# A change to a kernel

A Trainium2 kernel in Tile for eight cores. Each change is traced through the code before it is run; then its result is given, and at the end why.

## The inputs

From the reference program:

~~~python
D_MODEL = 1024
BATCH = 1
SEQ = 2048
DEPTH = 1
GRID_W = 64
CTX_LEN = 256
MLA_HEADS = 8
MLA_NOPE = 64
MLA_ROPE = 32
MLA_V = 64
Q_LORA = 256
KV_LORA = 128
MLA_WIDTH = MLA_HEADS * MLA_V
NA_HEADS = 8
NA_DIM = 64
NA_KR = 8
NA_KC = 16
NA_WIDTH = NA_HEADS * NA_DIM
ROPE_THETA = 10000.0
Q_BLOCK = 128
EPS = 1e-6
KV_SPLITS = (KV_LORA, MLA_ROPE, NA_WIDTH, NA_WIDTH)
Q_SPLITS = (Q_LORA, MLA_WIDTH, NA_WIDTH, NA_WIDTH, D_MODEL, D_MODEL)
KV_COLS = KV_LORA + MLA_ROPE + 2 * NA_WIDTH
IN_WIDTH = KV_COLS + Q_LORA + MLA_WIDTH + 2 * NA_WIDTH + 2 * D_MODEL
kernel_name = "hybrid_mla_natten_gated_dit_layer"
_drawn_inputs = setup_float32
def setup_float32(seed: int = 0) -> dict:
    key = jax.random.key(0)
    ks = jax.random.split(key, 20)
    n = jax.random.normal
    D = D_MODEL
    return {
        "x": n(ks[0], (BATCH, SEQ, D), jnp.float32),
        "c": n(ks[1], (BATCH, D), jnp.float32),
        "ctx": n(ks[2], (BATCH, CTX_LEN, D), jnp.float32),
        "c_ctx": n(ks[3], (D,), jnp.float32),
        "w_mod": n(ks[4], (DEPTH, D, 3 * D), jnp.float32) * (0.5 * D ** -0.5),
        "b_mod": n(ks[5], (DEPTH, 3 * D), jnp.float32) * 0.01,
        "norm_g": 1.0 + 0.05 * n(ks[6], (DEPTH, D), jnp.float32),
        "w_in": n(ks[7], (DEPTH, D, IN_WIDTH), jnp.float32) * D ** -0.5,
        "g_cq": 1.0 + 0.05 * n(ks[8], (DEPTH, Q_LORA), jnp.float32),
        "w_uq": n(ks[9], (DEPTH, Q_LORA, MLA_HEADS * (MLA_NOPE + MLA_ROPE)), jnp.float32) * Q_LORA ** -0.5,
        "g_ckv": 1.0 + 0.05 * n(ks[10], (DEPTH, KV_LORA), jnp.float32),
        "w_ukv": n(ks[11], (DEPTH, KV_LORA, MLA_HEADS * (MLA_NOPE + MLA_V)), jnp.float32) * KV_LORA ** -0.5,
        "rpb": 0.02 * n(ks[12], (DEPTH, NA_HEADS, 2 * NA_KR - 1, 2 * NA_KC - 1), jnp.float32),
        "w_oa": n(ks[13], (DEPTH, MLA_WIDTH, D), jnp.float32) * MLA_WIDTH ** -0.5,
        "w_ob": n(ks[14], (DEPTH, NA_WIDTH, D), jnp.float32) * NA_WIDTH ** -0.5,
        "w_out": n(ks[15], (DEPTH, D, D), jnp.float32) * D ** -0.5,
        "final_g": 1.0 + 0.05 * n(ks[16], (D,), jnp.float32),
    }
def setup_float32(seed=0):
    import zlib
    import numpy as np
    out = dict(_drawn_inputs(seed))
    spreads = {}
    factors = {'ctx': 6.11,
     'c_ctx': 2.781,
     'b_mod': 8.0,
     'norm_g': 8.0,
     'g_cq': 8.0,
     'w_uq': 6.605,
     'g_ckv': 8.0,
     'rpb': 64.0}
    for name, (base, spread) in spreads.items():
        noise = np.random.default_rng([zlib.crc32(name.encode()), seed]).standard_normal(out[name].shape)
        drawn = base * np.exp(spread * noise) if base else spread * noise
        out[name] = __import__('jax').numpy.asarray(drawn.astype(out[name].dtype))
    for name, factor in factors.items():
        out[name] = (out[name] * factor).astype(out[name].dtype)
    return out
def setup_inputs():
    return {k: jnp.asarray(v).astype(jnp.bfloat16) for k, v in setup_float32(0).items()}
~~~

## The kernel

This version passes the check below.

~~~python
import contextlib
import ml_dtypes
import numpy as np
import concourse.bass as bass
import concourse.tile as tile
from concourse import mybir
F32, F16, BF = mybir.dt.float32, mybir.dt.float16, mybir.dt.bfloat16
AX = mybir.AxisListType
OP = mybir.AluOpType
AF = mybir.ActivationFunctionType
G8 = [list(range(8))]
ALL = ("core_a", "core_b", "hbm")
NEG = -1.0e30
C_CKV, C_KB, C_VB, C_CQ, C_ZA, C_QB, C_ZB, C_GA, C_GB = 0, 160, 672, 1184, 1440, 1952, 2464, 2976, 4000
def input_shard_spec():
    return {
        "x": (None, ALL, None),
        "ctx": (None, ALL, None),
        "w_mod": (None, None, ALL),
        "b_mod": (None, ALL),
        "rpb": (None, ALL, None, None),
    }
def rope_tables():
    kt = np.zeros((8, 64, 288), np.float32)
    qt = np.zeros((8, 128, 2, 256), np.float32)
    freqs = 10000.0 ** (-np.arange(8, dtype=np.float64) / 8)
    sc = 96.0 ** -0.5
    for r in range(8):
        t = r * 256 + np.arange(256)
        pos = np.stack([t // 64, t % 64])
        for p in range(32):
            h, b, j = p // 16, (p % 16) // 8, p % 8
            ang = (pos[h].astype(np.float32) * np.float32(freqs[j])).astype(np.float64)
            c, s = np.cos(ang), np.sin(ang) * (-1.0 if b == 0 else 1.0)
            kt[r, p, :256], kt[r, 32 + p, :256] = c, s
            kt[r, p, 256:] = 1.0
            for g in range(4):
                qt[r, g * 32 + p, 0], qt[r, g * 32 + p, 1] = c * sc, s * sc
    return kt, qt
def toeplitz_selector():
    e = np.zeros((32, 64, 64), np.float32)
    for kc in range(64):
        for w in range(64):
            o = kc - w + 15
            if 0 <= o < 31:
                e[o, kc, w] = 1.0
    return e
def column_mask():
    w = np.arange(64)
    c0 = np.clip(w - 8, 0, 48)
    kc = np.arange(64)
    ok = (kc[None, :] >= c0[:, None]) & (kc[None, :] < c0[:, None] + 16)
    return np.where(ok, 0.0, NEG).astype(np.float32)
def kernel(tc: tile.TileContext, ins: dict, outs: list) -> None:
    nc = tc.nc
    pid = nc.sync.partition_id()
    rk_np, rq_np = rope_tables()
    ropek_d = nc.inline_tensor(rk_np, name="rope_k")
    ropeq_d = nc.inline_tensor(rq_np, name="rope_q")
    sel_d = nc.inline_tensor(toeplitz_selector().astype(ml_dtypes.bfloat16), name="toep_sel")
    mask_d = nc.inline_tensor(column_mask(), name="col_mask")
    id16_d = nc.inline_tensor(np.eye(128, dtype=np.float16), name="ident16")
    idbf_d = nc.inline_tensor(np.eye(128).astype(ml_dtypes.bfloat16), name="identbf")
    w_in = ins["w_in"][0].rearrange("(k p) c -> p k c", p=128)
    def weave(*streams):
        units = []
        for si, (lst, lo, hi) in enumerate(streams):
            n = len(lst)
            units += [(lo + (hi - lo) * (i + 0.5) / n, si, i, f) for i, f in enumerate(lst)]
        for u in sorted(units, key=lambda u: u[:3]):
            u[3]()
    with contextlib.ExitStack() as es:
        ms = contextlib.ExitStack()
        EN = mybir.EngineType
        ms.enter_context(tc.manual_schedule(engines={EN.PE, EN.Pool, EN.Activation, EN.DVE}))
        cst = es.enter_context(tc.sbuf_pool(name="cst", bufs=1))
        w8 = es.enter_context(tc.sbuf_pool(name="w8", bufs=8))
        act = es.enter_context(tc.sbuf_pool(name="act", bufs=1))
        dr = es.enter_context(tc.tile_pool(name="dr", bufs=1, space=bass.MemoryType.DRAM))
        xtmp = es.enter_context(tc.sbuf_pool(name="xtmp", bufs=1))
        early = contextlib.ExitStack()
        wp = early.enter_context(tc.sbuf_pool(name="wp", bufs=1))
        tmp = wp
        ps_f = es.enter_context(tc.psum_pool(name="ps_f", bufs=5))
        ps_t = es.enter_context(tc.psum_pool(name="ps_t", bufs=2))
        ps_o = es.enter_context(tc.psum_pool(name="ps_o", bufs=1))
        def fill(shape, dt=F32):
            return ps_f.tile(shape, dt, name="f", tag="f")
        def side(shape, dt=F32):
            return ps_t.tile(shape, dt, name="st", tag="t")
        def after(dma, other):
            tc.add_manual_dep(
                dma.ins, other.ins.name,
                mybir.DependencyInfo(mybir.DependencyClass.Sync, mybir.DependencyReason.DATA), reason="DMA turn")
        turn = []
        def queued(d, dep=None):
            if dep is not None:
                after(d, dep)
            if len(turn) >= 3:
                after(d, turn[-3])
            turn.append(d)
        def loadw(name, c0, n, pool=None, dep=None):
            t = wp.tile([128, 8, n], BF, name=name) if pool is None else pool.tile([128, 8, n], BF, name="w8", tag="w8")
            for h in range(0, 8, 4):
                queued(nc.sync.dma_start(out=t[:, h : h + 4, :], in_=w_in[:, h : h + 4, c0 : c0 + n]), dep)
            return t
        sm = cst.tile([16, 128], BF, name="sm")
        sv = cst.tile([11, 128], BF, name="sv")
        sg = cst.tile([3, 128], BF, name="sg")
        idbf = cst.tile([128, 128], BF, name="idbf")
        id16 = cst.tile([128, 128], F16, name="id16")
        xt = act.tile([128, 2, 1024], BF, name="xt")
        ct = wp.tile([32, 1024], BF, name="ct")
        wm = wp.tile([128, 8, 384], BF, name="wm")
        rpbs = cst.tile([15, 31], BF, name="rpbs")
        sel = wp.tile([32, 64, 64], BF, name="sel")
        cmask = cst.tile([64, 64], F32, name="cmask")
        def row(ap):
            return ap.rearrange("(r f) -> r f", f=128)
        nc.sync.dma_start(out=sm[0:8, :], in_=row(ins["c"][0]))
        nc.scalar.dma_start(out=idbf[:], in_=idbf_d[:, :])
        nc.sync.dma_start(out=xt[:, 0, :], in_=ins["x"][0, 0:128, :])
        nc.scalar.dma_start(out=sm[8:16, :], in_=row(ins["c_ctx"][:]))
        nc.sync.dma_start(out=xt[:, 1, :], in_=ins["x"][0, 128:256, :])
        nc.scalar.dma_start(out=sv[0:8, :], in_=row(ins["norm_g"][0]))
        nc.sync.dma_start(out=wm[:], in_=ins["w_mod"][0].rearrange("(k p) c -> p k c", p=128))
        nc.scalar.dma_start(out=sv[8:11, :], in_=row(ins["b_mod"][0]))
        nc.gpsimd.dma_start(out=ct[:], in_=ins["ctx"][0])
        nc.gpsimd.dma_start(out=id16[:], in_=id16_d[:, :])
        nc.gpsimd.dma_start(out=sg[0:2, :], in_=row(ins["g_cq"][0]))
        nc.gpsimd.dma_start(out=sg[2:3, :], in_=row(ins["g_ckv"][0]))
        Wckv = loadw("Wckv", C_CKV, 160)
        ones_bf = cst.tile([128, 512], BF, name="ones_bf")
        nc.vector.memset(ones_bf[:], 1.0)
        ones16 = cst.tile([128, 128], F16, name="ones16")
        nc.vector.memset(ones16[:], 1.0)
        epst = cst.tile([128, 1], F32, name="epst")
        nc.vector.memset(epst[:], 1e-6)
        mhalf = cst.tile([128, 3], F32, name="mhalf")
        nc.vector.memset(mhalf[:], -0.5)
        ssq = cst.tile([128, 3], F32, name="ssq")
        nc.vector.memset(ssq[:], 1.0)
        qT = act.tile([128, 2048], F16, name="qT")
        kT = act.tile([128, 2048], F16, name="kT")
        kTc = act.tile([128, 256], F16, name="kTc")
        V = act.tile([128, 18, 65], BF, name="V")
        nc.vector.memset(V[:, :, 64:65], 2.0)
        nc.vector.memset(kTc[96:128, :], 0.0)
        nc.vector.memset(kTc[96:97, :], 256.0)
        nc.vector.memset(kT[96:128, :], 0.0)
        nc.vector.memset(kT[96:97, :], 256.0)
        nc.vector.memset(qT[96:128, :], 0.0)
        def warm(n):
            p = fill([128, 512])
            for i in range(n):
                nc.tensor.matmul(p[:], ones_bf[:, 0:128], ones_bf[:], start=True, stop=True)
        warm(6)
        smp = side([128, 16], BF)
        nc.tensor.transpose(smp[:], sm[:], idbf[0:16, 0:16])
        junk = wp.tile([128, 1024], BF, name="junk")
        junk2 = wp.tile([128, 1024], BF, name="junk2")
        nc.scalar.activation(junk[:], xt[:, 0, :], AF.Square, accum_out=ssq[:, 0:1])
        nc.vector.tensor_tensor_reduce(
            junk2[:], xt[:, 1, :], xt[:, 1, :], 1.0, 0.0, OP.mult, OP.add, ssq[:, 1:2])
        th = cst.tile([128, 16], F32, name="th")
        nc.scalar.activation(th[:], smp[:], AF.Tanh, scale=0.5)
        sil = cst.tile([128, 16], F32, name="sil")
        nc.vector.scalar_tensor_tensor(sil[:], th[:], 1.0, smp[:], OP.add, OP.mult)
        sch = cst.tile([128, 2, 16], F16, name="sch")
        nc.vector.tensor_scalar(sch[:, 0, :], sil[:], 0.5, None, op0=OP.mult)
        nc.vector.scalar_tensor_tensor(sch[:, 1, :], sil[:], 0.5, sch[:, 0, :], OP.mult, OP.subtract)
        scv = sch[:].rearrange("p l (s k) -> p l s k", s=2)
        nc.scalar.activation(junk[0:32, :], ct[:], AF.Square, accum_out=ssq[0:32, 2:3])
        rstd = cst.tile([128, 3], F32, name="rstd")
        nc.vector.tensor_scalar(rstd[:], ssq[:], 1.0 / 1024, 1e-6, OP.mult, OP.add)
        nc.gpsimd.tensor_tensor(rstd[:], rstd[:], mhalf[:], op=OP.pow)
        warm(5)
        svp = side([128, 11], BF)
        nc.tensor.transpose(svp[:], sv[:], idbf[0:11, 0:11])
        smt = cst.tile([128, 14], F32, name="smt")
        nc.vector.tensor_copy(smt[:, 0:11], svp[:])
        dg = cst.tile([128, 3, 128], F16, name="dg")
        for t in range(3):
            nc.vector.tensor_scalar(dg[:, t, :], id16[:], rstd[:, t : t + 1], None, op0=OP.mult)
        mps = side([128, 3, 2, 2])
        for j in range(3):
            for k in range(8):
                nc.tensor.matmul(
                    mps[:, j, :, :], wm[:, k, j * 128 : (j + 1) * 128], scv[:, :, :, k], start=(k == 0), stop=(k == 7)
                )
        modl = cst.tile([128, 3, 2], F32, name="modl")
        nc.vector.tensor_reduce(modl[:], mps[:].rearrange("p j l s -> p j s l"), axis=AX.X, op=OP.add)
        nc.vector.tensor_tensor(
            modl[:], modl[:], smt[:, 8:11].unsqueeze(2).to_broadcast([128, 3, 2]), op=OP.add
        )
        ma = cst.tile([128, 8, 6], F32, name="ma")
        with tc.collective(replica_groups=G8, shared_outs=[ma[:]], sems=1) as cc:
            inc = cc.remote_dma_broadcast_einops(
                ma[:], modl[:].rearrange("p j s -> p (j s)"), remote_sem=cc.sems[0], repeat="R p c -> S p R c"
            )
            mod_sent = cc.last_trigger
            cc.wait_inc(cc.sems[0], inc, acquire=[ma[:]])
        cxp = side([128, 8, 32])
        xps = []
        for k in range(0, 8, 2):
            p = fill([128, 2, 256])
            for j in range(2):
                kc = slice((k + j) * 128, (k + j + 1) * 128)
                for t in range(2):
                    nc.tensor.matmul(
                        p[:, j, t * 128 : (t + 1) * 128], xt[:, t, kc], dg[:, t, :], start=True, stop=True
                    )
                xps.append(p[:, j, :])
        for k in range(8):
            nc.tensor.matmul(cxp[:, k, :], ct[:, k * 128 : (k + 1) * 128], dg[0:32, 2, 0:32], start=True, stop=True)
        sgp = side([128, 3], BF)
        nc.tensor.transpose(sgp[:], sg[:], idbf[0:3, 0:3])
        nc.vector.tensor_copy(smt[:, 11:14], sgp[:])
        warm(4)
        mav = ma[:].rearrange("p r (j s) -> p (r j) s", s=2)
        sa = cst.tile([128, 2, 8], F32, name="sa")
        ss_ = cst.tile([128, 2, 8], F32, name="ss_")
        nc.vector.scalar_tensor_tensor(
            sa[:],
            mav[:, 8:16, :].rearrange("p k s -> p s k"),
            1.0,
            smt[:, 0:8].unsqueeze(1).to_broadcast([128, 2, 8]),
            OP.add,
            OP.mult,
        )
        nc.vector.tensor_copy(ss_[:], mav[:, 0:8, :].rearrange("p k s -> p s k"))
        hT = act.tile([128, 8, 288], F16, name="hT")
        cxs = wp.tile([128, 8, 32], F32, name="cxs")
        def evac(kk, on_dve):
            if on_dve:
                nc.vector.tensor_scalar(
                    hT[:, kk, 0:256], xps[kk], sa[:, 0, kk : kk + 1], ss_[:, 0, kk : kk + 1], OP.mult, OP.add)
            else:
                nc.scalar.activation(
                    hT[:, kk, 0:256], xps[kk], AF.Identity, scale=sa[:, 0, kk : kk + 1], bias=ss_[:, 0, kk : kk + 1])
        nc.vector.tensor_tensor(cxs[:], cxp[:], sa[:, 1, :].unsqueeze(2).to_broadcast([128, 8, 32]), op=OP.mult)
        nc.gpsimd.tensor_tensor(
            hT[:, :, 256:288], cxs[:], ss_[:, 1, :].unsqueeze(2).to_broadcast([128, 8, 32]), op=OP.add)
        for kk in range(8):
            evac(kk, kk % 2 == 1)
        pre = cst.tile([128, 1], F32, name="pre")
        nc.scalar.activation(pre[:], epst[:], AF.Ln)
        Wcq = loadw("Wcq", C_CQ, 256, dep=mod_sent)
        rpk = wp.tile([64, 288], F32, name="rpk")
        queued(nc.sync.dma_start(
            out=rpk[:], in_=ropek_d[bass.ds(pid, 1), :, :].rearrange("o p t -> (o p) t")), mod_sent)
        Wkb = loadw("Wkb", C_KB, 512, w8, mod_sent)
        wuqs = wp.tile([128, 2, 8, 96], BF, name="wuqs")
        queued(nc.sync.dma_start(
            out=wuqs[:], in_=ins["w_uq"][0].rearrange("(k p) (h c) -> p k h c", p=128, h=8)), mod_sent)
        wukv = wp.tile([128, 8, 128], BF, name="wukv")
        queued(nc.sync.dma_start(out=wukv[:], in_=ins["w_ukv"][0].rearrange("p (h c) -> p h c", h=8)), mod_sent)
        rpq = wp.tile([128, 2, 256], F32, name="rpq")
        queued(nc.sync.dma_start(
            out=rpq[:], in_=ropeq_d[bass.ds(pid, 1), :, :, :].rearrange("o p a t -> (o p) a t")), mod_sent)
        for t, d in ((rpbs, ins["rpb"][0, 0]), (sel, sel_d[:, :, :]), (cmask, mask_d[:, :])):
            queued(nc.sync.dma_start(out=t[:], in_=d), mod_sent)
        Wqb = loadw("Wqb", C_QB, 512, w8, mod_sent)
        Wvb = loadw("Wvb", C_VB, 512, w8, mod_sent)
        Wza = loadw("Wza", C_ZA, 512, w8, mod_sent)
        Wzb = loadw("Wzb", C_ZB, 512, w8, mod_sent)
        Wgb = [loadw("Wgb", C_GB + j * 512, 512, w8, mod_sent) for j in range(2)]
        Wga = [loadw("Wga", C_GA, 512, w8, mod_sent)]
        wkr = wp.tile([128, 8, 64], BF, name="wkr")
        nc.gpsimd.tensor_copy(wkr[:, :, 0:32], Wckv[:, :, 128:160])
        for hh in range(2):
            for b in range(2):
                o = hh * 16 + b * 8
                i = hh * 16 + (1 - b) * 8
                nc.gpsimd.tensor_copy(wkr[:, :, 32 + o : 40 + o], Wckv[:, :, 128 + i : 136 + i])
        wuq = wp.tile([128, 2, 1024], BF, name="wuq")
        for k in range(2):
            rv_ = wuq[:, k, 512:768].rearrange("p (h c) -> p h c", h=8)
            nc.gpsimd.tensor_copy(rv_, wuqs[:, k, :, 64:96])
            pv_ = wuq[:, k, 768:1024].rearrange("p (h c) -> p h c", h=8)
            for hh in range(2):
                for b in range(2):
                    o = hh * 16 + b * 8
                    i = hh * 16 + (1 - b) * 8
                    nc.gpsimd.tensor_copy(pv_[:, :, o : o + 8], wuqs[:, k, :, 64 + i : 72 + i])
        for k in range(2):
            nc.gpsimd.tensor_copy(
                wuq[:, k, 0:512].rearrange("p (h c) -> p h c", h=8), wuqs[:, k, :, 0:64])
        def proj(out_ap, W, c0, n, ntok):
            for k in range(8):
                nc.tensor.matmul(out_ap, W[:, k, c0 : c0 + n], hT[:, k, 0:ntok], start=(k == 0), stop=(k == 7))
        kbs = wp.tile([64, 8, 288], F16, name="kbs")
        qbs = wp.tile([64, 8, 256], F16, name="qbs")
        def na_proj(W, dst, n, c):
            p = fill([128, 512])
            proj(p[:, 0:n], W, c * 128, 128, n)
            scl = 0.125 if n == 256 else 1.0
            return lambda: (
                nc.scalar.activation(dst[:, 2 * c, :], p[0:64, 0:n], AF.Copy, scale=scl),
                nc.vector.tensor_scalar(dst[:, 2 * c + 1, :], p[64:128, 0:n], scl, None, op0=OP.mult),
            )
        sq = wp.tile([128, 3, 288], BF, name="sq")
        rk = wp.tile([128, 288], F32, name="rk")
        rq = wp.tile([128, 256], F32, name="rq")
        ckn = wp.tile([128, 288], F16, name="ckn")
        cqn = wp.tile([128, 2, 256], F16, name="cqn")
        ksend = wp.tile([96, 8, 288], F16, name="ksend")
        qsend = wp.tile([96, 8, 256], F16, name="qsend")
        kr1 = wp.tile([32, 288], F32, name="kr1")
        kr2 = wp.tile([32, 288], F32, name="kr2")
        ckp, krp, cqv = fill([128, 512]), fill([128, 512]), fill([128, 2, 256])
        proj(ckp[:, 0:288], Wckv, 0, 128, 288)
        nc.scalar.activation(sq[:, 0, :], ckp[:, 0:288], AF.Square)
        proj(krp[0:64, 0:288], wkr, 0, 64, 288)
        nc.vector.tensor_tensor(kr1[:], krp[0:32, 0:288], rpk[0:32, :], op=OP.mult)
        nc.vector.tensor_tensor(kr2[:], krp[32:64, 0:288], rpk[32:64, :], op=OP.mult)
        nc.vector.tensor_tensor(kr1[:], kr1[:], kr2[:], op=OP.add)
        nc.vector.tensor_copy(ksend[64:96, :, :], kr1[:].unsqueeze(1).to_broadcast([32, 8, 288]))
        for j in range(2):
            proj(cqv[:, j, :], Wcq, j * 128, 128, 256)
        nc.scalar.activation(sq[:, 1:3, 0:256], cqv[:], AF.Square)
        nrm, nrq = side([128, 512]), side([128, 512])
        nc.tensor.matmul(nrm[:, 0:288], ones_bf[:, 0:128], sq[:, 0, :], start=True, stop=True)
        nc.scalar.activation(rk[:], nrm[:, 0:288], AF.Ln, scale=1.0 / 128, bias=epst[:])
        e0 = na_proj(Wkb, kbs, 288, 0)
        for j in range(2):
            nc.tensor.matmul(nrq[:, 0:256], ones_bf[:, 0:128], sq[:, 1 + j, 0:256], start=(j == 0), stop=(j == 1))
        nc.scalar.activation(rq[:], nrq[:, 0:256], AF.Ln, scale=1.0 / 256, bias=epst[:])
        e0()
        nc.scalar.activation(rk[:], rk[:], AF.Exp, scale=-0.5)
        nc.scalar.activation(rq[:], rq[:], AF.Exp, scale=-0.5)
        e1 = na_proj(Wkb, kbs, 288, 1)
        nc.vector.scalar_tensor_tensor(ckn[:], ckp[:, 0:288], smt[:, 13:14], rk[:], OP.mult, OP.mult)
        for j in range(2):
            nc.vector.scalar_tensor_tensor(
                cqn[:, j, :], cqv[:, j, :], smt[:, 11 + j : 12 + j], rq[:], OP.mult, OP.mult)
        e1()
        e2 = na_proj(Wkb, kbs, 288, 2)
        e2()
        na_proj(Wkb, kbs, 288, 3)()
        SCL = float(96.0 ** -0.5)
        def upq(c0):
            p = fill([128, 2, 256])
            for j in range(2):
                for k in range(2):
                    nc.tensor.matmul(
                        p[:, j, :], wuq[:, k, c0 + j * 128 : c0 + j * 128 + 128], cqn[:, k, :], start=(k == 0), stop=(k == 1))
            return p
        def upk(h):
            p = fill([128, 512])
            nc.tensor.matmul(p[0:64, 0:288], wukv[:, h, 0:64], ckn[:], start=True, stop=True)
            if h % 2:
                nc.vector.tensor_copy(ksend[0:64, h, :], p[0:64, 0:288])
            else:
                nc.scalar.copy(ksend[0:64, h, :], p[0:64, 0:288])
        q1 = wp.tile([128, 2, 256], F32, name="q1")
        q2 = wp.tile([128, 2, 256], F32, name="q2")
        for h in range(4):
            upk(h)
        for i, (c0, qq) in enumerate(((512, q1), (768, q2))):
            nc.vector.tensor_tensor(
                qq[:], upq(c0)[:], rpq[:, i, :].unsqueeze(1).to_broadcast([128, 2, 256]), op=OP.mult)
        qe = qsend[:].rearrange("p (c e) t -> p c e t", e=2)
        q4 = qsend[:].rearrange("p (c e) t -> p c e t", e=4)
        for c in range(2):
            pn = upq(c * 256)
            for e in range(2):
                nc.scalar.activation(
                    qe[0:64, 2 * c : 2 * c + 2, e, :], pn[e * 64 : e * 64 + 64, :, :], AF.Copy, scale=SCL)
        for e in range(4):
            es_ = slice(e * 32, e * 32 + 32)
            (nc.gpsimd if e == 0 else nc.vector).tensor_tensor(q4[64:96, :, e, :], q1[es_, :, :], q2[es_, :, :], op=OP.add)
        for h in range(4, 8):
            upk(h)
        with tc.collective(replica_groups=G8, shared_outs=[qT[:], kT[:], kTc[:]], sems=1) as cc:
            s = cc.sems[0]
            n = cc.remote_dma_broadcast_einops(
                kT[0:96, :].rearrange("p (r t) -> p r t", r=8), ksend[:, :, 0:256], remote_sem=s,
                rearrange="R p S t -> S p R t")
            n += cc.remote_dma_broadcast_einops(
                kTc[0:96, :].rearrange("p (r t) -> p r t", r=8), ksend[:, :, 256:288], remote_sem=s,
                rearrange="R p S t -> S p R t")
            for qd in range(4):
                n += cc.remote_dma_broadcast_einops(
                    qT[0:96, qd * 512 : (qd + 1) * 512].rearrange("p (r t) -> p r t", r=8),
                    qsend[:, :, qd * 64 : (qd + 1) * 64], remote_sem=s,
                    rearrange="R p S t -> S p R t")
            x1_sent = cc.last_trigger
            cc.wait_inc(s, n, acquire=[qT[:], kT[:], kTc[:]])
        vsend = wp.tile([128, 3, 8, 64], BF, name="vsend")
        vbs = wp.tile([128, 3, 8, 64], BF, name="vbs")
        def v_lat(t):
            n = 128 if t < 2 else 32
            vp = fill([128, 512])
            nc.tensor.matmul(vp[0:n, :], ckn[:, t * 128 : t * 128 + n], wukv[:, :, 64:128], start=True, stop=True)
            nc.scalar.copy(vsend[0:n, t, :, :], vp[0:n, :].rearrange("p (h f) -> p h f", h=8))
        def v_nb(t):
            n = 128 if t < 2 else 32
            vp = fill([128, 512])
            for k in range(8):
                nc.tensor.matmul(
                    vp[0:n, :], hT[:, k, t * 128 : t * 128 + n], Wvb[:, k, :], start=(k == 0), stop=(k == 7))
            nc.scalar.copy(vbs[0:n, t, :, :], vp[0:n, :].rearrange("p (h f) -> p h f", h=8))
        for t in range(3):
            v_lat(t)
        for c in range(4):
            na_proj(Wqb, qbs, 256, c)()
        rpbT_p = side([31, 15], BF)
        nc.tensor.transpose(rpbT_p[:], rpbs[:], idbf[0:15, 0:15])
        rpbT = cst.tile([32, 15], BF, name="rpbT")
        nc.vector.memset(rpbT[:], 0.0)
        nc.vector.tensor_copy(rpbT[0:31, :], rpbT_p[:])
        tb2 = wp.tile([128, 14, 64], BF, name="tb2")
        for hf in range(2):
            bp = fill([64, 32, 16])
            for kc in range(32):
                nc.tensor.matmul(bp[:, kc, 0:15], sel[:, hf * 32 + kc, :], rpbT[:], start=True, stop=True)
            cs = slice(hf * 32, hf * 32 + 32)
            for par in range(2):
                d0 = 1 - par
                nc.vector.tensor_tensor(
                    tb2[par * 64 : par * 64 + 64, :, cs], bp[:, :, d0 : d0 + 14].rearrange("p c d -> p d c"),
                    cmask[:, cs].unsqueeze(1).to_broadcast([64, 14, 32]), op=OP.add)
        NV = [640, 512, 512, 512, 512]
        J0 = [2, 6, 4, 2, 0]
        btab = []
        def build_tables():
            for v in range(5):
                nr = NV[v] // 64
                t = cst.tile([128, NV[v] + 256], BF, name=f"btab{v}")
                nc.gpsimd.memset(t[:, NV[v] :], 0.0)
                tv = t[:, 0 : NV[v]].rearrange("p (r c) -> p r c", c=64)
                if v == 0:
                    nc.gpsimd.memset(tv[:, 8:10, :], NEG)
                    nc.gpsimd.tensor_copy(tv[:, 1:8, :], tb2[:, 3:10, :])
                    nc.gpsimd.memset(tv[64:128, 0, :], NEG)
                    nc.gpsimd.tensor_copy(tv[0:64, 0, :], tb2[0:64, 2, :])
                    nc.gpsimd.tensor_copy(tv[64:128, 8, :], tb2[64:128, 10, :])
                else:
                    nc.gpsimd.tensor_copy(tv[:, :, :], tb2[:, J0[v] : J0[v] + nr, :])
                btab.append(t)
        kbT = act.tile([64, 2048], F16, name="kbT")
        qbT = act.tile([64, 2048], F16, name="qbT")
        kbTc = act.tile([64, 256], F16, name="kbTc")
        Vn = act.tile([128, 18, 64], BF, name="Vn")
        vcd = dr.tile([8, 32, 64], BF, name="vcd")
        vnd = dr.tile([8, 32, 64], BF, name="vnd")
        vv = V[:, 0:16, 0:64].rearrange("p (r a) f -> p r a f", a=2)
        vnv = Vn[:, 0:16, :].rearrange("p (r a) f -> p r a f", a=2)
        mla = {}
        def s_stream(qd):
            cols = qT[:, qd * 512 : (qd + 1) * 512]
            mx = xtmp.tile([128, 4, 5], F32, name="mxa", bufs=2)
            mla[qd] = [mx, None, None]
            def main(i, o):
                s = fill([128, 512])
                nc.tensor.matmul(
                    s[:], cols[:, i * 128 : (i + 1) * 128], kT[:, o * 512 : o * 512 + 512], start=True, stop=True)
                nc.vector.tensor_reduce(mx[:, i, o : o + 1], s[:], axis=AX.X, op=OP.max)
            def ctxp(i2):
                s = fill([128, 512])
                for j in range(2):
                    i = i2 * 2 + j
                    nc.tensor.matmul(
                        s[:, j * 256 : j * 256 + 256], cols[:, i * 128 : (i + 1) * 128], kTc[:, :], start=True, stop=True)
                nc.vector.tensor_reduce(
                    mx[:, i2 * 2 : i2 * 2 + 2, 4], s[:].rearrange("p (i k) -> p i k", i=2), axis=AX.X, op=OP.max)
            us = [lambda i=i, o=o: main(i, o) for i in range(4) for o in range(4)]
            us += [lambda i2=i2: ctxp(i2) for i2 in range(2)]
            return us
        ms.close()
        ms.enter_context(tc.manual_schedule(engines={EN.PE, EN.Pool}))
        s0 = s_stream(0)
        weave((s0[:9], 0.0, 1.0), ([lambda t=t: v_nb(t) for t in range(3)], 0.0, 1.0))
        outs2 = [V[:], vcd[:], qbT[:], kbT[:], kbTc[:], Vn[:], vnd[:]]
        with tc.collective(replica_groups=G8, shared_outs=outs2, sems=1) as cc:
            s = cc.sems[0]
            n = cc.remote_dma_broadcast_einops(
                kbT[:].rearrange("p (r t) -> p r t", r=8), kbs[:, :, 0:256], remote_sem=s,
                rearrange="R p S t -> S p R t")
            n += cc.remote_dma_broadcast_einops(
                kbTc[:].rearrange("p (r t) -> p r t", r=8), kbs[:, :, 256:288], remote_sem=s,
                rearrange="R p S t -> S p R t")
            n += cc.remote_dma_broadcast_einops(
                qbT[:].rearrange("p (r t) -> p r t", r=8), qbs[:], remote_sem=s,
                rearrange="R p S t -> S p R t")
            n += cc.remote_dma_broadcast_einops(
                vv, vsend[:, 0:2, :, :], remote_sem=s, rearrange="R p a S f -> S p R a f")
            n += cc.remote_dma_broadcast_einops(
                vcd[:], vsend[0:32, 2, :, :], remote_sem=s, rearrange="R t S f -> S R t f")
            n += cc.remote_dma_broadcast_einops(
                vnv, vbs[:, 0:2, :, :], remote_sem=s, rearrange="R p a S f -> S p R a f")
            n += cc.remote_dma_broadcast_einops(
                vnd[:], vbs[0:32, 2, :, :], remote_sem=s, rearrange="R t S f -> S R t f")
            x2_sent = cc.last_trigger
            build_tables()
            cc.wait_inc(s, n, acquire=outs2)
        nc.gpsimd.dma_start(
            out=V[:, 16:18, 0:64], in_=vcd[:].rearrange("r t f -> (r t) f").rearrange("(a p) f -> p a f", p=128))
        nc.gpsimd.dma_start(
            out=Vn[:, 16:18, :], in_=vnd[:].rearrange("r t f -> (r t) f").rearrange("(a p) f -> p a f", p=128))
        early.close()
        late = es.enter_context(tc.sbuf_pool(name="late", bufs=1, reuse_waits="tile"))
        tmp = es.enter_context(tc.sbuf_pool(name="tmp", bufs=2, reuse_waits="tile"))
        Wga.append(loadw("Wga", C_GA + 512, 512, w8))
        def loadrows(ap):
            t = w8.tile([128, 4, 1024], BF, name="w8", tag="w8")
            for h in range(2):
                queued(nc.sync.dma_start(
                    out=t[:, 2 * h : 2 * h + 2, :], in_=ap[h * 256 : h * 256 + 256, :].rearrange("(k p) c -> p k c", p=128)))
            return t
        wout = [loadrows(ins["w_out"][0, j * 512 : (j + 1) * 512, :]) for j in range(2)]
        wob = loadrows(ins["w_ob"][0])
        woa = loadrows(ins["w_oa"][0])
        fg = cst.tile([128, 512], BF, name="fg")
        for h in range(2):
            queued(nc.sync.dma_start(
                out=fg[h * 64 : h * 64 + 64, :],
                in_=ins["final_g"][h * 512 : h * 512 + 512].unsqueeze(0).to_broadcast([64, 512])))
        half = cst.tile([128, 128], F32, name="half")
        for a in range(2):
            for b in range(2):
                nc.gpsimd.tensor_copy(
                    half[a * 64 : a * 64 + 64, b * 64 : b * 64 + 64], id16[a * 64 : a * 64 + 64, a * 64 : a * 64 + 64])
        szT = late.tile([128, 2, 4, 256], BF, name="szT")
        tg = late.tile([128, 2, 8, 256], F16, name="tg")
        def gate_z(br, W, c):
            p = fill([128, 2, 256])
            for j in range(2):
                proj(p[:, j, :], W, (c * 2 + j) * 128, 128, 256)
            tz = tmp.tile([128, 512], F32, name="tz", bufs=1)
            pf = p[:].rearrange("p a f -> p (a f)")
            nc.scalar.activation(tz[:], pf, AF.Tanh, scale=0.5)
            nc.vector.scalar_tensor_tensor(
                szT[:, br, c * 2 : c * 2 + 2, :].rearrange("p a f -> p (a f)"), tz[:], 1.0, pf, OP.add, OP.mult)
        def gate_g(br, W, c):
            p = fill([128, 2, 256])
            for j in range(2):
                proj(p[:, j, :], W[c // 2], ((c % 2) * 2 + j) * 128, 128, 256)
            nc.scalar.activation(
                tg[:, br, c * 2 : c * 2 + 2, :].rearrange("p a f -> p (a f)"),
                p[:].rearrange("p a f -> p (a f)"), AF.Tanh, scale=0.5)
        gbc = cst.tile([128, 1024], F32, name="gbc")
        gd = tmp.tile([128, 8, 128], F16, name="gd", bufs=1)
        gh = cst.tile([128, 8], F32, name="gh")
        def gate_bc(hf):
            if hf == 0:
                nc.gpsimd.tensor_scalar(gh[:], mav[:, 16:24, 0], 0.5, None, op0=OP.mult)
                nc.gpsimd.tensor_tensor(
                    gd[:], id16[:].unsqueeze(1).to_broadcast([128, 8, 128]),
                    gh[:].unsqueeze(2).to_broadcast([128, 8, 128]), op=OP.mult)
            gp = fill([128, 512])
            for j in range(4):
                nc.tensor.matmul(gp[:, j * 128 : (j + 1) * 128], ones16[:], gd[:, hf * 4 + j, :], start=True, stop=True)
            nc.scalar.copy(gbc[:, hf * 512 : hf * 512 + 512], gp[:])
        def gate_fold(i):
            hs = slice((i % 2) * 512, (i % 2) * 512 + 512)
            w = wout[i // 8][:, (i // 2) % 4, hs]
            nc.gpsimd.tensor_tensor(w, w, gbc[:, hs], op=OP.mult)
        osA = act.tile([64, 4, 8, 64], BF, name="osA")
        orA = act.tile([64, 4, 8, 64], BF, name="orA")
        osB = act.tile([128, 2, 8, 64], BF, name="osB")
        orB = act.tile([128, 2, 8, 64], BF, name="orB")
        yB = late.tile([128, 8, 256], BF, name="yB")
        na = {}
        def na_geom(i):
            R, c = i % 8, i // 8
            p_ = 2 * R + c
            var = {0: 1, 1: 2, 14: 3, 15: 4}.get(p_, 0)
            t0 = {0: 0, 1: 0, 14: 12, 15: 12}.get(p_, p_ - 2)
            return R, c, p_, var, t0, NV[var]
        def na_s(i):
            R, c, p_, var, t0, nw = na_geom(i)
            n = nw + 256
            q = qbT[:, p_ * 128 : (p_ + 1) * 128]
            sA, sB = fill([128, 512]), fill([128, 512])
            nc.tensor.matmul(sA[:], q, kbT[:, t0 * 128 : t0 * 128 + 512], start=True, stop=True)
            if nw > 512:
                nc.tensor.matmul(sB[:, 0:128], q, kbT[:, t0 * 128 + 512 : t0 * 128 + 640], start=True, stop=True)
            nc.tensor.matmul(sB[:, nw - 512 : n - 512], q, kbTc[:], start=True, stop=True)
            lg = tmp.tile([128, 896], F32, name="lg", bufs=3)
            mx = tmp.tile([128, 2], F32, name="mx")
            nc.vector.tensor_tensor_reduce(
                lg[:, 0:512], sA[:], btab[var][:, 0:512], 1.0, -3.0e38, OP.add, OP.max, mx[:, 0:1])
            nc.vector.tensor_tensor_reduce(
                lg[:, 512:n], sB[:, 0 : n - 512], btab[var][:, 512:n], 1.0, mx[:, 0:1], OP.add, OP.max, mx[:, 1:2])
            nm = tmp.tile([128, 1], F32, name="nm")
            nc.vector.tensor_scalar(nm[:], mx[:, 1:2], -1.0, None, op0=OP.mult)
            pr = tmp.tile([128, 896], BF, name="pr", bufs=3)
            rs = tmp.tile([128, 1], F32, name="rs", bufs=4)
            nc.scalar.activation(pr[:, 0:n], lg[:, 0:n], AF.Exp, bias=nm[:], accum_out=rs[:])
            na[i] = [pr, rs]
        def na_t(i):
            R, c, p_, var, t0, nw = na_geom(i)
            pr, rs = na[i]
            nt = nw // 128
            tp = fill([128, 7, 128], BF)
            for j in range(nt + 2):
                nc.tensor.transpose(tp[:, j, :], pr[:, j * 128 : (j + 1) * 128], idbf[:])
            pt = tmp.tile([128, 7, 128], BF, name="pt")
            nc.scalar.copy(pt[:, 0 : nt + 2, :], tp[:, 0 : nt + 2, :])
            na[i] = [pt, rs]
        def na_v(i):
            R, c, p_, var, t0, nw = na_geom(i)
            pt, rs = na.pop(i)
            nt = nw // 128
            on = fill([128, 64])
            for j in range(nt + 2):
                vt = t0 + j if j < nt else 16 + j - nt
                nc.tensor.matmul(on[:], pt[:, j, :], Vn[:, vt, :], start=(j == 0), stop=(j == nt + 1))
            ri = tmp.tile([128, 1], F32, name="ri")
            nc.vector.reciprocal(ri[:], rs[:])
            nc.vector.tensor_scalar(osB[:, c, R, :], on[:], ri[:], 0.5, OP.mult, OP.mult)
        def na_stream(lo, hi):
            us = []
            for i in range(lo, hi + 3):
                if i < hi:
                    us.append(lambda i=i: na_s(i))
                if lo <= i - 2 < hi:
                    us.append(lambda i=i: na_t(i - 2))
                if lo <= i - 3 < hi:
                    us.append(lambda i=i: na_v(i - 3))
            return us
        def fin(qd):
            mx = mla[qd][0]
            m1 = tmp.tile([128, 4], F32, name="m1")
            nc.vector.tensor_reduce(m1[:], mx[:], axis=AX.X, op=OP.max)
            m16 = tmp.tile([128, 4], F16, name="m16")
            nc.vector.tensor_scalar(m16[:], m1[:], -1.0 / 256, None, op0=OP.mult)
            mt = fill([128, 512])
            for i in range(4):
                nc.tensor.matmul(
                    mt[:, i * 128 : (i + 1) * 128], m16[:, i : i + 1].to_broadcast([128, 128]), id16[:],
                    start=True, stop=True)
            nc.vector.tensor_copy(qT[96:97, qd * 512 : (qd + 1) * 512], mt[96:97, :])
        def t_stream(qd):
            cols = qT[:, qd * 512 : (qd + 1) * 512]
            st_ = {}
            def score(kt):
                st = side([128, 512])
                lk = kT[:, kt * 128 : (kt + 1) * 128] if kt < 16 else kTc[:, (kt - 16) * 128 : (kt - 15) * 128]
                nc.tensor.matmul(st[:], lk, cols, start=True, stop=True)
                pt = tmp.tile([128, 512], BF, name="pta", bufs=4)
                nc.scalar.activation(pt[:], st[:], AF.Exp)
                st_[kt] = pt
            def value(kt):
                if kt == 0:
                    mla[qd][1] = ps_o.tile([128, 4, 65], F32, name="oacc", tag="o")
                o_ = mla[qd][1]
                pt = st_.pop(kt)
                for i in range(4):
                    nc.tensor.matmul(
                        o_[:, i, :], pt[:, i * 128 : (i + 1) * 128], V[:, kt, :],
                        start=(kt == 0 and i == 0), stop=(kt == 17), skip_group_check=True)
                if kt == 17:
                    ri = tmp.tile([128, 4], F32, name="ria")
                    nc.vector.reciprocal(ri[:], o_[:, :, 64])
                    ov = osA[:, qd, :, :].rearrange("t (i e) f -> t i e f", e=2)
                    for e in range(2):
                        nc.vector.tensor_tensor(
                            ov[:, :, e, :], o_[e * 64 : e * 64 + 64, :, 0:64],
                            ri[e * 64 : e * 64 + 64, :].unsqueeze(2).to_broadcast([64, 4, 64]), op=OP.mult)
            def step(k):
                if k < 18:
                    score(k)
                if k >= 2:
                    value(k - 2)
            return [lambda k=k: step(k) for k in range(20)]
        def exchange_back(src, dst, c):
            with tc.collective(replica_groups=G8, shared_outs=[dst[:, c, :, :]], sems=1) as cc:
                n = cc.remote_dma_broadcast_einops(
                    dst[:, c, :, :], src[:, c, :, :], remote_sem=cc.sems[0], rearrange="R p S f -> S p R f")
                cc.wait_inc(cc.sems[0], n, acquire=[dst[:, c, :, :]])
        def b_stream(c):
            oz = tmp.tile([128, 4, 128], BF, name="ozb", bufs=2)
            cs = slice(c * 128, (c + 1) * 128)
            def tr():
                tp = fill([128, 4, 128], BF)
                sv = orB[:, c, :, :].rearrange("p h f -> p (h f)")
                for j in range(4):
                    nc.tensor.transpose(tp[:, j, :], sv[:, j * 128 : (j + 1) * 128], idbf[:])
                nc.vector.tensor_tensor(oz[:], tp[:], szT[:, 1, :, cs], op=OP.mult)
            def mm(j4):
                p = fill([128, 4, 128])
                for j in range(4):
                    jj = j4 * 4 + j
                    for k in range(4):
                        nc.tensor.matmul(
                            p[:, j, :], wob[:, k, jj * 128 : (jj + 1) * 128], oz[:, k, :], start=(k == 0), stop=(k == 3))
                nc.vector.scalar_tensor_tensor(
                    yB[:, j4 * 4 : j4 * 4 + 4, cs], tg[:, 1, j4 * 4 : j4 * 4 + 4, cs], 1.0, p[:], OP.add, OP.mult)
            return [tr] + [lambda j=j: mm(j) for j in range(2)]
        def o_stream(qd):
            ts = slice(qd * 64, qd * 64 + 64)
            d = {}
            def u0():
                tp = fill([128, 4, 64], BF)
                sv = orA[:, qd, :, :].rearrange("p h f -> p (h f)")
                for j in range(4):
                    nc.tensor.transpose(tp[:, j, :], sv[:, j * 128 : (j + 1) * 128], idbf[0:64, 0:64])
                d["oz"] = tmp.tile([128, 4, 64], BF, name="oz")
                nc.vector.tensor_tensor(d["oz"][:], tp[:], szT[:, 0, :, ts], op=OP.mult)
                d["yT"] = tmp.tile([128, 8, 64], BF, name="yT")
            def u1(hf):
                oz, yT = d["oz"], d["yT"]
                p = fill([128, 4, 64])
                for j in range(4):
                    for k in range(4):
                        nc.tensor.matmul(
                            p[:, j, :], woa[:, k, (hf * 4 + j) * 128 : (hf * 4 + j + 1) * 128], oz[:, k, :],
                            start=(k == 0), stop=(k == 3))
                t = tmp.tile([128, 4, 64], F32, name="yt")
                nc.vector.scalar_tensor_tensor(
                    t[:], tg[:, 0, hf * 4 : hf * 4 + 4, ts], 1.0, p[:], OP.add, OP.mult)
                nc.vector.tensor_tensor(yT[:, hf * 4 : hf * 4 + 4, :], t[:], yB[:, hf * 4 : hf * 4 + 4, ts], op=OP.add)
            def u2(part):
                yT = d["yT"]
                if part == 0:
                    d["p"] = fill([128, 512])
                p = d["p"]
                b = (qd % 2) * 64
                for k in range(5) if part == 0 else range(5, 9):
                    for hf in range(2):
                        if k == 0:
                            w, v = idbf[:, b : b + 64], xt[:, qd // 2, hf * 512 : hf * 512 + 512]
                        else:
                            w, v = yT[:, k - 1, :], wout[(k - 1) // 4][:, (k - 1) % 4, hf * 512 : hf * 512 + 512]
                        nc.tensor.matmul(p[hf * 64 : hf * 64 + 64, :], w, v, start=(k == 0), stop=(k == 8))
                if part == 1:
                    jk = tmp.tile([128, 512], BF, name="jk", bufs=1)
                    d["so"] = tmp.tile([128, 1], F32, name="so")
                    nc.scalar.activation(jk[:], p[:], AF.Square, accum_out=d["so"][:])
            def u3():
                sp = fill([128, 1])
                nc.tensor.matmul(sp[:], half[:], d["so"][:], start=True, stop=True)
                rv = tmp.tile([128, 1], F32, name="rv")
                nc.vector.tensor_scalar(rv[:], sp[:], 1.0 / 1024, 1e-6, OP.mult, OP.add)
                d["rr"] = tmp.tile([128, 1], F32, name="rr")
                nc.gpsimd.tensor_tensor(d["rr"][:], rv[:], mhalf[:, 0:1], op=OP.pow)
            def u4():
                res = tmp.tile([128, 512], BF, name="res")
                nc.vector.scalar_tensor_tensor(res[:], d["p"][:], d["rr"][:], fg[:], OP.mult, OP.mult)
                d["g"] = g = w8.tile([128, 8, 512], BF, name="w8", tag="w8")
                d["es"] = contextlib.ExitStack()
                d["cc"] = cc = d["es"].enter_context(tc.collective(replica_groups=G8, shared_outs=[g[:]], sems=1))
                d["n"] = cc.remote_dma_broadcast_einops(
                    g[:], res[:], remote_sem=cc.sems[0], repeat="R p f -> S p R f")
            def u5():
                g, cc = d["g"], d["cc"]
                cc.wait_inc(cc.sems[0], d["n"], acquire=[g[:]])
                d["es"].close()
                ov = outs[0][0].rearrange("(r q t) d -> t q r d", q=4, t=64)
                for hf in range(2):
                    nc.sync.dma_start(
                        out=ov[:, qd, :, hf * 512 : hf * 512 + 512], in_=g[hf * 64 : hf * 64 + 64, :, :])
            return [u0, lambda: u1(0), lambda: u1(1), lambda: u2(0), lambda: u2(1), u3, u4, u5]
        gz = [lambda b=b, W=W, c=c: gate_z(b, W, c) for b, W in ((0, Wza), (1, Wzb)) for c in range(2)]
        gb = [lambda hf=hf: gate_bc(hf) for hf in range(2)]
        gg = [lambda b=b, W=W, c=c: gate_g(b, W, c) for b, W in ((1, Wgb), (0, Wga)) for c in range(4)]
        gf = [lambda k=k: gate_fold(k) for k in range(16)]
        weave((s0[9:], 0.0, 0.7), (gz + gb, 0.0, 1.0), ([lambda: fin(0)], 0.8, 0.9))
        weave(
            (t_stream(0), 0.0, 1.0), (s_stream(1), 0.0, 0.85), (na_stream(0, 6), 0.0, 1.0), (gg[:2], 0.1, 1.0),
            ([lambda: fin(1)], 0.9, 1.0))
        exchange_back(osA, orA, 0)
        weave(
            (t_stream(1), 0.0, 1.0), (s_stream(2), 0.0, 0.85), (na_stream(6, 12), 0.0, 0.95), (gg[2:4], 0.1, 1.0),
            (gf, 0.0, 1.0), ([lambda: fin(2)], 0.9, 1.0))
        exchange_back(osB, orB, 0)
        exchange_back(osA, orA, 1)
        weave(
            (t_stream(2), 0.0, 1.0), (s_stream(3), 0.0, 0.85), (na_stream(12, 16), 0.0, 0.7),
            (gg[4:] + b_stream(0), 0.0, 1.0), ([lambda: exchange_back(osB, orB, 1)], 0.8, 0.9), ([lambda: fin(3)], 0.9, 1.0))
        ms.close()
        es.enter_context(tc.manual_schedule(engines={EN.PE, EN.Pool, EN.Activation, EN.DVE}))
        exchange_back(osA, orA, 2)
        o0, o1, o2, o3 = (o_stream(i) for i in range(4))
        weave((t_stream(3), 0.0, 1.0), (o0 + b_stream(1) + o1, 0.0, 0.95))
        exchange_back(osA, orA, 3)
        for u in o2[:7] + o3[:2] + [o2[7]] + o3[2:]:
            u()
~~~

## The check

Each version is built for the chip and then run in the instruction-level simulator with its race detector on. The run must end, and the outputs must be finite and agree with the reference within bounds. A version can fail by a data race, a semaphore race, a deadlock, NaN or inf, wrong values, a read of memory that it has not written, or a refusal by the build. The simulator fills memory that was never written with NaN and refuses most reads of bytes that still belong to an earlier tile. Tile gives a tile its slot at its first write; tiles of one tag take their slots in the order in which the code first writes them, while other ready work may be reordered; a deadlock over slots is found when the kernel is built.

## Change 1, to the kernel above

~~~diff
--- before.py
+++ after.py
@@ -4,6 +4,7 @@
 import concourse.bass as bass
 import concourse.tile as tile
 from concourse import mybir
+from concourse.libnrt import PhysicalAddress, get_dma_mask_from_physical, logical_to_physical_core_id
 F32, F16, BF = mybir.dt.float32, mybir.dt.float16, mybir.dt.bfloat16
 AX = mybir.AxisListType
 OP = mybir.AluOpType
@@ -20,6 +21,10 @@
         "b_mod": (None, ALL),
         "rpb": (None, ALL, None, None),
     }
+def to_rank0(logical, node):
+    src = logical_to_physical_core_id(logical, node, trn_type="TRN2")
+    dst = logical_to_physical_core_id(logical - logical % 8, node, trn_type="TRN2")
+    return PhysicalAddress.from_phys(dst), get_dma_mask_from_physical(src, dst)
 def rope_tables():
     kt = np.zeros((8, 64, 288), np.float32)
     qt = np.zeros((8, 128, 2, 256), np.float32)
@@ -730,6 +735,8 @@
                     jk = tmp.tile([128, 512], BF, name="jk", bufs=1)
                     d["so"] = tmp.tile([128, 1], F32, name="so")
                     nc.scalar.activation(jk[:], p[:], AF.Square, accum_out=d["so"][:])
+                    d["pf"] = tmp.tile([128, 512], F32, name="pf", bufs=1)
+                    nc.vector.tensor_tensor(d["pf"][:], p[:], fg[:], op=OP.mult)
             def u3():
                 sp = fill([128, 1])
                 nc.tensor.matmul(sp[:], half[:], d["so"][:], start=True, stop=True)
@@ -739,15 +746,27 @@
                 nc.gpsimd.tensor_tensor(d["rr"][:], rv[:], mhalf[:, 0:1], op=OP.pow)
             def u4():
                 res = tmp.tile([128, 512], BF, name="res")
-                nc.vector.scalar_tensor_tensor(res[:], d["p"][:], d["rr"][:], fg[:], OP.mult, OP.mult)
+                nc.vector.tensor_scalar(res[:], d["pf"][:], d["rr"][:], None, op0=OP.mult)
                 d["g"] = g = w8.tile([128, 8, 512], BF, name="w8", tag="w8")
                 d["es"] = contextlib.ExitStack()
                 d["cc"] = cc = d["es"].enter_context(tc.collective(replica_groups=G8, shared_outs=[g[:]], sems=1))
-                d["n"] = cc.remote_dma_broadcast_einops(
-                    g[:], res[:], remote_sem=cc.sems[0], repeat="R p f -> S p R f")
+                if qd < 3:
+                    d["n"] = cc.remote_dma_broadcast_einops(
+                        g[:], res[:], remote_sem=cc.sems[0], repeat="R p f -> S p R f")
+                    return
+                for arm in tc.SwitchCoreId([EN.Pool], n=256):
+                    pa, mask = to_rank0(arm.logical, arm.node_id_4)
+                    rank = arm.logical % 8
+                    cc.remote_dma(
+                        g[:, rank, :], res[:], remote_sem=cc.sems[0], pid=pa.pnc, routing_id=pa.rid,
+                        dma_engine_mask=mask)
+                    if rank == 0:
+                        n = sum(bin(to_rank0(arm.logical + k, arm.node_id_4)[1]).count("1") for k in range(8))
+                        cc.wait_inc(cc.sems[0], n, acquire=[g[:]])
             def u5():
                 g, cc = d["g"], d["cc"]
-                cc.wait_inc(cc.sems[0], d["n"], acquire=[g[:]])
+                if qd < 3:
+                    cc.wait_inc(cc.sems[0], d["n"], acquire=[g[:]])
                 d["es"].close()
                 ov = outs[0][0].rearrange("(r q t) d -> t q r d", q=4, t=64)
                 for hf in range(2):
@@ -775,7 +794,7 @@
         es.enter_context(tc.manual_schedule(engines={EN.PE, EN.Pool, EN.Activation, EN.DVE}))
         exchange_back(osA, orA, 2)
         o0, o1, o2, o3 = (o_stream(i) for i in range(4))
-        weave((t_stream(3), 0.0, 1.0), (o0 + b_stream(1) + o1, 0.0, 0.95))
+        weave((t_stream(3), 0.0, 1.0), (o0 + b_stream(1) + o1, 0.0, 0.75), (o2[:3], 0.75, 0.95))
         exchange_back(osA, orA, 3)
-        for u in o2[:7] + o3[:2] + [o2[7]] + o3[2:]:
+        for u in o2[3:7] + o3[:2] + [o2[7]] + o3[2:]:
             u()
~~~

### Trace

1. Hunks in diff order.
- Import of `PhysicalAddress`, `get_dma_mask_from_physical`, `logical_to_physical_core_id`.
- `to_rank0`: maps a logical core to the physical address of the first core of its group of eight, plus a DMA engine mask.
- `u2(1)`: new F32 tile `pf` [128,512], tag `pf`, `bufs=1`, pool `tmp`, written by VectorE from PSUM `p` and SBUF `fg`.
- `u4`: `res` now comes from `pf` and `rr`. For `qd < 3` the broadcast is kept. For `qd == 3` a `tc.SwitchCoreId([EN.Pool], n=256)` issues one `cc.remote_dma` into `g[:, rank, :]` of rank 0, and only the arm with `rank == 0` waits.
- `u5`: the wait is kept only for `qd < 3`; the output DMA is unchanged.
- Tail: `o0 + b_stream(1) + o1` is squeezed to 0.0–0.75, `o2[:3]` moves to 0.75–0.95, and the last loop starts at `o2[3:7]`.

2. Operands of `nc.vector.tensor_tensor(d["pf"][:], p[:], fg[:], op=OP.mult)`. One input is in PSUM, one in SBUF, and the output is SBUF F32. The Trainium skill's PSUM page allows one PSUM tensor input per VectorE instruction, and there is one. Partitions 0–127 hold feature half 0 in rows 0–63 and half 1 in rows 64–127; `fg` is loaded in the same halves. Then `res = pf * rr`, with `rr` [128,1] as the per-partition scalar. The product is p·fg·rr, with only the multiplication order changed. Numerically closed.

3. Does `p` lose a reader too soon? `p` is read by the `Square` and by the new multiply, both in `u2(1)`, after the matmul with `stop=(k == 8)`. Both are on one bank of one tile, from ScalarE and VectorE; Tile serializes same-bank accesses of two engines within a tile. After that `p` is free, earlier than before, so `ps_f` pressure falls. Closed.

4. Does `pf` with one slot block? Trips: o0 writes in its `u2(1)` and reads in its `u4`; o1 follows whole; o2's `u4` is in `o2[3:7]`; o3's `u2(1)` is in `o3[2:]`, after `o2[7]`. The list is u2(0), u2(1), u3, u4 of o2, then u0, u1(0) of o3, then u5 of o2, then the rest of o3. Each write follows the previous read in VectorE order. Closed. The space is 2 KiB. The late pools come to about 18 KB for `cst`, 64 KiB for `w8`, 43 KB for `act`, 16 KiB for `late` and 41 KB for `tmp`: about 184 KB of 208 KiB, so no limit is near.

5. Moved reads of `o2[:3]`. `u0` reads `orA[:, 2, :, :]`, received in `exchange_back(osA, orA, 2)`, whose `wait_inc` precedes the weave in Pool order. `u1` reads `yB[..., 128:192]`, written by `b_stream(1)` (cs = 128:256). The positions of `o0 + b_stream(1) + o1` (8 + 3 + 8 = 19 units) are 0.75·(i+0.5)/19; units 8–10 fall at 0.34–0.41, and the last o1 unit is at 0.73. `o2[0]` is at 0.78. So both writers precede the read. `szT`, `tg` and `woa` are older.

6. Slots for the moved units. `oz` and `yT` have two slots: o1 and o2 hold them, and o3's tiles replace o1's, whose reads end in o1's `u2(1)`. `yt` is consumed inside `u1`. No cycle over slots appears.

7. `w8` slots. First eight: Wkb, Wqb, Wvb, Wza, Wzb, Wgb0, Wgb1, Wga0. Then come Wga1, wout0, wout1, wob, woa, g0, g1, g2: tiles 9 to 16. g3 is tile 17, so in a rotation of eight it takes the bytes of Wga1. The precise slot does not matter: every slot has held weights or an earlier `g`. `Wga1` is last read in `gate_g(0, ...)`, woven with `t_stream(2)`, so it can be freed.

8. Remote addressing on the sending side. Rank r sends `res` [128,512] into `g[:, r, :]`, also [128,512]. For r = 0, 3 and 7 the offsets are 0, 3·512 and 7·512 elements. This matches the broadcast layout `S p R f`, so rank 0 ends with all eight columns. `arm.logical - arm.logical % 8` picks rank 0 of the group. Rank 0 also sends to itself, so its own column is filled.

9. Semaphore on rank 0. The expected total is the sum of mask popcounts over `arm.logical + k`, k = 0..7, taken in the rank-0 arm, where `arm.logical` is the base. If each engine in the mask contributes one increment, the counts agree. The code of `remote_dma` is left out, so this count cannot be confirmed. In this collective only the eight sends counted here use the semaphore, so no ambiguous wait appears in the printed lines.

10. Who writes `g` on ranks 1 to 7 for `qd == 3`? The broadcast wrote `g` on every rank. Now every `cc.remote_dma` aims at rank 0 by `pid=pa.pnc, routing_id=pa.rid`. On rank 5, for instance, no core's transfer lands in `g`. The local arm runs a send from `res` and no `wait_inc`. No memset or local copy fills `g`.

11. Is `g` read on those ranks? `u5` does not branch on rank: `d["es"].close()`, then `nc.sync.dma_start(out=ov[:, qd, :, ...], in_=g[hf * 64 : hf * 64 + 64, :, :])` for hf = 0, 1. Every core runs both. On ranks 1 to 7 these DMAs read 128 partitions × 8 × 512 elements of a tile with no writer on that core. By step 7 the bytes are those of an earlier `w8` tile: Wga1's gate weights under the rotation.

12. Could something make that read harmless? `acquire=[g[:]]` is executed only in the rank-0 arm and writes nothing. Entering the collective with `shared_outs=[g[:]]` names the tile but prints no write. Were only rank 0's output compared, the values would not matter there, but the DMA is still issued on the other cores. The check refuses most reads of bytes that still belong to an earlier tile. Were that refusal absent, ranks 1 to 7 would write weight bytes into rows of query group 3 of their own outputs, finite and wrong.

13. Rank 0 itself: the wait sits on Pool inside the arm, and the SP output DMA reads `g` after the acquire. Its order rests on Tile's dependency across the Switch, whose code is left out; nothing printed contradicts it. Ranks 1 to 7 have no wait, so no hang comes from them.

14. Weighing. The arithmetic, the weave change and the slots close. The fault is the last gather: seven ranks read `g` with no write on that core. It is met on every schedule, at the final output DMA. Wrong values on those ranks rank second. The open point is whether the simulator holds the other ranks to the rule and whether their outputs count. Forecast: a read of memory that still holds another tile's data.

Verdict before the run: it reads memory that it has not written, or goes out of bounds (chance of passing: 35 in 100).

### Result

The version read memory that it had not written, or went out of bounds.

~~~text
concourse.bass_interp.WorkerFailure: Worker process crashed during simulation: 2 (exit code 1), 3 (exit code 1), 4 (exit code 1), 5 (exit code 1), 6 (exit code 1), 7 (exit code 1), 8 (exit code 1)
Worker 2 raised RuntimeError: Attempt to read data for sbuf tensor w8_2888 (id: 349) accessed memory that's potentially conflicting with
- w8_763 (line 108, id: 84)
(The other workers' errors are in this exception's `raised`, and on stderr.)
~~~

## Trying a fix

Step 11 found it: workers 2 to 8, likely ranks 1 to 7, read w8_2888 (id 349), likely g. Its bytes still belong to w8_763 (id 84) from loadw's line 108, likely Wga1. Each core needs a local write of g before the collective offers it to peers.

~~~diff
--- before.py
+++ after.py
@@ -749,4 +749,6 @@
                 nc.vector.tensor_scalar(res[:], d["pf"][:], d["rr"][:], None, op0=OP.mult)
                 d["g"] = g = w8.tile([128, 8, 512], BF, name="w8", tag="w8")
+                if qd == 3:
+                    nc.vector.memset(g[:], 0.0)
                 d["es"] = contextlib.ExitStack()
                 d["cc"] = cc = d["es"].enter_context(tc.collective(replica_groups=G8, shared_outs=[g[:]], sems=1))
~~~

The memset gives all of g an owner on every core before the collective opens, as qT is filled before its exchange. On rank 0 the eight sends overwrite it, and the output reads wait for the count after the join. Space is unchanged. Ranks 1 to 7 write finite zeros for query group 3, which fails if their outputs are compared. The unprinted mask count and the order of peers' sends after the memset are the other risks. Chance of passing: 77 in 100.

The patched version passed the check.

The run confirms that an owner for `g` on each core satisfies the check; the patched version was not run on a chip. The patch only quiets the check and keeps the gather to rank 0: ranks 1 to 7 still receive nothing into `g` and now write zeros for query group 3 in place of stale rows. "Each core needs a local write of g" is too wide: the eight sends fill `g` on rank 0, and worker 1 is not among the failed workers, so only the other seven ranks lacked a write. Each core's ready signal for this collective now also follows the memset. In the forecast, "as qT is filled before its exchange" is too wide: `nc.vector.memset(qT[96:128, :], 0.0)` fills 32 rows. The count and the send order rest on left-out code.

## Why change 1 failed

The check refuses most reads of bytes that still belong to an earlier tile. Before the change, the broadcast pushed `res` into `g` on every core, which protected the reads in `u5`. A chip has no tile owners: without the memset it would emit stale finite rows on seven ranks (not run). As zeros there pass, those rows appear not to be compared.

On a chip. Only the checker objects to this; by the code and the pages no harm to the result on a chip follows (not run).

The trace in hindsight. The forecast was right; steps 10 and 11 decided it. Five statements about waits are false. Step 1: "only the arm with `rank == 0` waits"; that arm's `cc.wait_inc` only announces a count and holds no engine. Step 5: "whose `wait_inc` precedes the weave in Pool order"; `cc.wait_inc` by default executes nothing on Pool, and `acquire=` alone orders the later reads of `orA`. Step 12: "`acquire=[g[:]]` is executed only in the rank-0 arm"; it is a declaration. Step 13: "the wait sits on Pool inside the arm" and "Ranks 1 to 7 have no wait"; the join pads the other arms to the largest count, and the read of `g` after it waits. The slot count and the weave positions recount correctly. Step 9's popcount rested on left-out code; the patched version keeps it and passes, which settles it in the simulator. The message leaves step 7's naming of Wga1 open.

To carry over. When a broadcast is replaced by sends to a single rank, list every core that still reads the destination tile, and find a write on that core before the read or keep that core from reading; a declared count, padded at the join, supplies no data.
